# A change to a kernel

A Trainium2 kernel in Tile for eight cores. Each change is traced through the code before it is run; then its result is given, and at the end why.

## The inputs

From the reference program:

~~~python
D_MODEL = 1024
BATCH = 1
SEQ = 1024
DEPTH = 1
DEC_BATCH = 1
DEC_SEQ = 2048
PAST_LEN = 128
GRID_W = 64
N_MEM = 256
HEAD_DIM = 64
N_HEADS = 8
N_KV_HEADS = 2
ATTN_W = N_HEADS * HEAD_DIM
KV_W = N_KV_HEADS * HEAD_DIM
POOL_W = 256
POOL_WINDOWS = (2, 4, 8, 16)
POOL_GROUP = POOL_W // len(POOL_WINDOWS)
N_XHEADS = 4
XATTN_W = N_XHEADS * HEAD_DIM
MIX_W = POOL_W + ATTN_W + XATTN_W
IN_W = 2 * POOL_W + 2 * ATTN_W + 2 * KV_W + 2 * XATTN_W
Q_BLOCK = 128
ROPE_THETA = 10000.0
ROPE_PAIRS = HEAD_DIM // 4
EPS = 1e-6
kernel_name = "hybrid_pool_gqa_memory_encoder"
SPLITS = [int(i) for i in np.cumsum([POOL_W, POOL_W, ATTN_W, KV_W, KV_W, ATTN_W, XATTN_W])]
_drawn_inputs = setup_float32
def setup_float32(seed: int = 0) -> dict:
    key = jax.random.key(0)
    ks = jax.random.split(key, 16)
    f32 = jnp.float32
    def gain(k, shape):
        return 1.0 + 0.02 * jax.random.normal(k, shape, f32)
    return {
        "x_prompt": jax.random.normal(ks[0], (BATCH, SEQ, D_MODEL), f32),
        "x_sample": jax.random.normal(ks[1], (DEC_BATCH, DEC_SEQ, D_MODEL), f32),
        "mem_prompt": jax.random.normal(ks[2], (BATCH, N_MEM, D_MODEL), f32),
        "mem_sample": jax.random.normal(ks[3], (DEC_BATCH, N_MEM, D_MODEL), f32),
        "norm_pre": gain(ks[4], (DEPTH, D_MODEL)),
        "norm_post": gain(ks[5], (DEPTH, D_MODEL)),
        "w_in": jax.random.normal(ks[6], (DEPTH, D_MODEL, IN_W), f32) * D_MODEL ** -0.5,
        "pool_w": jax.random.normal(ks[7], (DEPTH, len(POOL_WINDOWS), POOL_GROUP, POOL_GROUP), f32) * POOL_GROUP ** -0.5,
        "pool_scale": 1.0 + 0.1 * jax.random.normal(ks[8], (DEPTH, POOL_W), f32),
        "q_norm": gain(ks[9], (DEPTH, HEAD_DIM)),
        "k_norm": gain(ks[10], (DEPTH, HEAD_DIM)),
        "mem_norm": gain(ks[11], (DEPTH, D_MODEL)),
        "w_mem_kv": jax.random.normal(ks[12], (DEPTH, D_MODEL, 2 * XATTN_W), f32) * D_MODEL ** -0.5,
        "w_out": jax.random.normal(ks[13], (DEPTH, MIX_W, D_MODEL), f32) * MIX_W ** -0.5,
    }
def setup_float32(seed=0):
    import zlib
    import numpy as np
    out = dict(_drawn_inputs(seed))
    spreads = {}
    factors = {'norm_pre': 2.757, 'norm_post': 3.824, 'q_norm': 8.0, 'k_norm': 8.0, 'mem_norm': 8.0}
    for name, (base, spread) in spreads.items():
        noise = np.random.default_rng([zlib.crc32(name.encode()), seed]).standard_normal(out[name].shape)
        drawn = base * np.exp(spread * noise) if base else spread * noise
        out[name] = __import__('jax').numpy.asarray(drawn.astype(out[name].dtype))
    for name, factor in factors.items():
        out[name] = (out[name] * factor).astype(out[name].dtype)
    return out
def setup_inputs():
    return {k: jnp.asarray(v).astype(jnp.bfloat16) for k, v in setup_float32(0).items()}
~~~

## The kernel

This version passes the check below.

~~~python
import numpy as np
import concourse.bass as bass
from concourse import mybir
from concourse.libnrt import get_dma_mask_from_physical, logical_to_physical_core_id, physical_to_logical_core_id
F32 = mybir.dt.float32
F16 = mybir.dt.float16
BF16 = mybir.dt.bfloat16
AF = mybir.ActivationFunctionType
OP = mybir.AluOpType
AX = mybir.AxisListType
GROUPS = [list(range(8))]
EPS = 1e-6
def input_shard_spec():
    ax = ("core_a", "core_b", "hbm")
    return {
        "mem_prompt": (None, ax, None),
        "mem_sample": (None, ax, None),
    }
def rope_tables():
    freqs = 10000.0 ** (-np.arange(16, dtype=np.float64) / 16)
    tab = np.zeros((8, 128, 3, 2, 64), np.float32)
    p = np.arange(128)
    for c in range(8):
        for j, t in enumerate((256 * c + p, 256 * c + 128 + p, 128 * c + p)):
            row = (t // 64)[:, None] * freqs
            col = (t % 64)[:, None] * freqs
            tab[c, :, j, 0] = np.concatenate([np.cos(row), np.cos(row), np.cos(col), np.cos(col)], 1)
            tab[c, :, j, 1] = np.concatenate([-np.sin(row), np.sin(row), -np.sin(col), np.sin(col)], 1)
    return tab.reshape(8, 128, 384)
def edge_tables():
    tab = np.ones((8, 128, 2, 5, 8), np.float32)
    for c in range(8):
        for half in range(2):
            for hi in range(2):
                w = (2, 4, 8, 16)[2 * half + hi]
                for e, (T, t0) in enumerate(((2048, 256 * c), (2048, 256 * c + 248), (1024, 128 * c), (1024, 128 * c + 120))):
                    t = t0 + np.arange(8)
                    cnt = np.clip(t + w // 2, 0, T) - np.clip(t - w // 2, 0, T)
                    tab[c, hi * 64:hi * 64 + 64, half, e] = w / cnt
                tab[c, hi * 64:hi * 64 + 64, half, 4] = 1.0 / w
    return tab.reshape(8, 128, 80)
def halo_masks():
    m = np.ones((8, 96, 1), np.float32)
    m[0, 64:72] = 0
    m[0, 80:88] = 0
    m[7, 72:80] = 0
    m[7, 88:96] = 0
    return m
U0, GP0, Q0, K0, GA0, QX0, GX0 = 0, 256, 512, 1024, 1280, 1792, 2048
TC = (8, 136, 280)
KP, VP, KM, VMEM = 0, 256, 388, 516
NT = 416
def mates(arm):
    node, phys = divmod(arm, 128)
    logical = physical_to_logical_core_id(phys, node)
    return [node * 128 + logical_to_physical_core_id(logical - logical % 8 + r, node, trn_type="TRN2") for r in range(8)]
def routes(arm):
    m = mates(arm)
    assert all(k // 8 == arm // 8 for k in m)
    return m.index(arm), m[0] % 128, get_dma_mask_from_physical(arm % 128, m[0] % 128)
def kernel(tc, ins, outs):
    nc = tc.nc
    xp, xs = ins["x_prompt"], ins["x_sample"]
    rope_d = nc.inline_tensor(rope_tables(), name="rope_tab")
    edge_d = nc.inline_tensor(edge_tables(), name="edge_tab")
    mask_d = nc.inline_tensor(halo_masks(), name="halo_mask")
    ident_d = nc.inline_tensor(np.eye(128, dtype=np.float16), name="ident_tab")
    from contextlib import ExitStack
    from itertools import chain
    es = ExitStack()
    with es:
        st = es.enter_context(tc.sbuf_pool(name="st", bufs=1))
        wk = es.enter_context(tc.sbuf_pool(name="wk", bufs=2))
        wk1 = es.enter_context(tc.sbuf_pool(name="wk1", bufs=1))
        pp = es.enter_context(tc.sbuf_pool(name="pp", bufs=6))
        wpool = tc.sbuf_pool(name="wpool", bufs=1)
        wp = wpool.__enter__()
        psA = es.enter_context(tc.psum_pool(name="psA", bufs=2))
        psB = es.enter_context(tc.psum_pool(name="psB", bufs=2))
        psC = es.enter_context(tc.psum_pool(name="psC", bufs=2))
        psD = es.enter_context(tc.psum_pool(name="psD", bufs=2))
        x_t = [st.tile([128, 1024], BF16, name=f"x{j}") for j in range(3)]
        x3 = st.tile([96, 1024], BF16, name="x3")
        ident = st.tile([128, 128], F16, name="ident")
        g18 = st.tile([18, 128], BF16, name="g18")
        nrm_qk = st.tile([128, 2, 64], BF16, name="nrm_qk")
        nc.scalar.dma_start(out=ident[:], in_=ident_d[:, :])
        nc.scalar.dma_start(out=g18[0:8, :], in_=ins["norm_pre"][0].rearrange("(a p) -> a p", p=128))
        nc.scalar.dma_start(out=g18[8:16, :], in_=ins["mem_norm"][0].rearrange("(a p) -> a p", p=128))
        nc.scalar.dma_start(out=g18[16:18, :], in_=ins["pool_scale"][0].rearrange("(a p) -> a p", p=128))
        nc.scalar.dma_start(out=nrm_qk[:, 1, :], in_=ins["k_norm"][0:1, :].broadcast_to([128, 64]))
        nc.scalar.dma_start(out=nrm_qk[:, 0, :], in_=ins["q_norm"][0:1, :].broadcast_to([128, 64]))
        pid = nc.sync.partition_id()
        nc.sync.dma_start(out=x_t[0][:], in_=xs[0, bass.ds(pid * 256, 128), :])
        nc.sync.dma_start(out=x_t[1][:], in_=xs[0, bass.ds(pid * 256 + 128, 128), :])
        w_in = wp.tile([128, 8, 2304], BF16, name="w_in")
        w_in_d = ins["w_in"][0].rearrange("(kt p) n -> p kt n", p=128)
        def load_w(c0, n):
            return nc.sync.dma_start(out=w_in[:, :, c0:c0 + n], in_=w_in_d[:, :, c0:c0 + n])
        load_w(K0, 256)
        rope = st.tile([128, 3, 2, 64], F32, name="rope")
        nc.sync.dma_start(out=rope[:].rearrange("p a b c -> p (a b c)"), in_=rope_d[bass.ds(pid, 1), :, :].rearrange("a p f -> (a p) f"))
        load_w(Q0, 512)
        load_w(GA0, 512)
        nc.sync.dma_start(out=x_t[2][:], in_=xp[0, bass.ds(pid * 128, 128), :])
        nc.sync.dma_start(out=x3[0:32, :], in_=ins["mem_prompt"][0])
        nc.sync.dma_start(out=x3[32:64, :], in_=ins["mem_sample"][0])
        nc.sync.dma_start(out=x3[64:72, :], in_=xp[0, bass.ds((pid * 128 + 1016) % 1024, 8), :])
        nc.sync.dma_start(out=x3[72:80, :], in_=xp[0, bass.ds((pid * 128 + 128) % 1024, 8), :])
        nc.sync.dma_start(out=x3[80:88, :], in_=xs[0, bass.ds((pid * 256 + 2040) % 2048, 8), :])
        nc.sync.dma_start(out=x3[88:96, :], in_=xs[0, bass.ds((pid * 256 + 256) % 2048, 8), :])
        mask = st.tile([96, 1], F32, name="mask")
        nc.sync.dma_start(out=mask[:], in_=mask_d[bass.ds(pid, 1), :, :].rearrange("a p f -> (a p) f"))
        w_mem = wp.tile([128, 8, 512], BF16, name="w_mem")
        pw = st.tile([128, 2, 128], BF16, name="pw")
        edge = st.tile([128, 2, 5, 8], F32, name="edge")
        w_out = st.tile([128, 8, 1024], BF16, name="w_out")
        gpost = st.tile([128, 1024], BF16, name="gpost")
        def order(later, earlier):
            tc.add_manual_dep(later.ins, earlier.ins.name, mybir.DependencyInfo(mybir.DependencyClass.NoSync, mybir.DependencyReason.DATA), reason="order")
        mark = {}
        def pin(matmul):
            if "st" in mark:
                order(matmul, mark["st"])
        def behind(send, *dmas):
            for dma in dmas:
                tc.add_manual_dep(dma.ins, send.ins.name, mybir.DependencyInfo(mybir.DependencyClass.Sync, mybir.DependencyReason.DATA), reason="send first")
        def loads2(send):
            load_x = load_w(QX0, 512)
            load_mem = nc.sync.dma_start(out=w_mem[:], in_=ins["w_mem_kv"][0].rearrange("(kt p) n -> p kt n", p=128))
            behind(send, load_x, load_mem, load_w(U0, 512))
        def loads3(send):
            pwd = ins["pool_w"][0].rearrange("(f b) c d -> b c f d", b=2)
            behind(
                send,
                nc.sync.dma_start(out=edge[:].rearrange("p a b c -> p (a b c)"), in_=edge_d[bass.ds(pid, 1), :, :].rearrange("a p f -> (a p) f")),
                *[nc.sync.dma_start(out=pw[b * 64:b * 64 + 64, :, b * 64:b * 64 + 64], in_=pwd[b]) for b in range(2)],
                nc.sync.dma_start(out=w_out[:], in_=ins["w_out"][0].rearrange("(kt p) n -> p kt n", p=128)),
                nc.sync.dma_start(out=gpost[:], in_=ins["norm_post"][0:1, :].broadcast_to([128, 1024])),
            )
        zero = st.tile([128, 512], F16, name="zero")
        nc.vector.memset(zero[:], 0.0)
        nhalf = st.tile([128, 16], F32, name="nhalf")
        nc.gpsimd.memset(nhalf[:], -0.5)
        warm = st.tile([128, 1], F32, name="warm")
        nc.gpsimd.memset(warm[:], 1.0)
        nc.gpsimd.tensor_tensor(warm[:], warm[:], nhalf[:, 0:1], OP.pow)
        nc.vector.memset(pw[:], 0.0)
        sS = st.tile([128, 512], F16, name="sS")
        sV = st.tile([128, 264], F16, name="sV")
        sP = st.tile([128, 772], F16, name="sP")
        nc.vector.memset(sS[:], 1.0)
        nc.vector.memset(sP[:, KP:VP], 1.0)
        nc.vector.memset(sP[:, VP:KM], 2.0)
        nc.vector.memset(sP[:, KM:772], 0.0)
        nc.vector.memset(sV[:], 2.0)
        GS = st.tile([128, 8, 512], F16, name="GS")
        GV = st.tile([128, 8, 264], F16, name="GV")
        GP = st.tile([128, 8, 772], F16, name="GP")
        QA = [st.tile([128, 4, 128], F16, name=f"QA{j}") for j in range(3)]
        QB = [st.tile([128, 4, 128], F16, name=f"QB{j}") for j in range(3)]
        for j in range(3):
            nc.vector.memset(QA[j][64:65, :, :], 0.0)
            nc.vector.memset(QB[j][0:64, :, :], 0.0)
        gT = st.tile([128, 18], F32, name="gT")
        fixed = tc.manual_schedule(engines={mybir.EngineType.PE, mybir.EngineType.Pool})
        fixed.__enter__()
        warmup = psC.tile([128, 512], F32, name="c")
        def keep_warm(n):
            for _ in range(n):
                nc.tensor.matmul(warmup[:], lhsT=zero[:, 0:128], rhs=zero[:], start=True, stop=True)
        keep_warm(9)
        ps = psC.tile([128, 512], F32, name="c")
        nc.tensor.matmul(ps[:, 0:18], lhsT=g18[:], rhs=ident[0:18, 0:18], start=True, stop=True)
        keep_warm(9)
        nc.vector.tensor_copy(gT[:], ps[:, 0:18])
        psch = st.tile([128, 2], F32, name="psch")
        nc.vector.tensor_scalar(psch[:], gT[:, 16:18], 0.5, None, OP.mult)
        swap = nrm_qk[:].rearrange("p a (x b i) -> p a x b i", x=2, b=2)
        tabs = [st.tile([128, 3, 2, 64], F32, name=f"tab{a}") for a in range(2)]
        hT = st.tile([128, 8, NT], F16, name="hT")
        memT = st.tile([128, 8, 64], F16, name="memT")
        def rstd_of(ssq, n, scale, rows=128, tag="rstd"):
            v = wk.tile([128, 16], F32, name="var_" + tag)
            var = nc.gpsimd.tensor_scalar(v[:rows, :n], ssq, scale, EPS, OP.mult, OP.add)
            if tag in mark:
                order(var, mark[tag])
            r = wk.tile([128, 16], F32, name=tag)
            mark["pow"] = nc.gpsimd.tensor_tensor(r[:rows, :n], v[:rows, :n], nhalf[:rows, :n], OP.pow)
            return r
        def prep(j):
            x, rows = (x_t[j], 128) if j < 3 else (x3, 96)
            junk = wk1.tile([128, 1024], BF16, name="junk")
            ssq = wk.tile([128, 1], F32, name="ssq")
            square = nc.scalar.activation(junk[:rows, :], x[:rows, :], AF.Square, accum_out=ssq[:rows, :])
            if j > 1:
                order(square, mark["sq"])
            yield
            r = rstd_of(ssq[:rows, :], 1, 1.0 / 1024, rows)
            if j == 3:
                nc.gpsimd.tensor_mul(r[:96, 0:1], r[:96, 0:1], mask[:])
            yield
            h = wk.tile([128, 1024], F16, name="h")
            scaled = nc.vector.tensor_scalar(h[:rows, :], x[:rows, :], r[:rows, 0:1], None, OP.mult)
            if j == 3:
                order(scaled, mark["h"])
            yield
            if j < 3:
                halves = [pool.tile([128, 4, 128], F16, name=tag) for pool, tag in ((psB, "b") if j == 2 else (psC, "c"), (psD, "d"))]
                pt = [halves[kt // 4][:, kt % 4, :] for kt in range(8)]
            else:
                whole = psC.tile([128, 8, 128], F16, name="c")
                pt = [whole[:, kt, 0:rows] for kt in range(8)]
            for kt in range(8):
                nc.tensor.transpose(pt[kt], h[:rows, kt * 128:kt * 128 + 128], ident[:rows, :rows])
            yield
            if j < 3:
                for kt in range(4, 8):
                    evac = nc.scalar.mul(hT[:, kt, TC[j]:TC[j] + 128], pt[kt], gT[:, kt:kt + 1])
                if j == 2:
                    mark["sq"] = evac
                mark["h"] = nc.vector.tensor_mul(hT[:, 0:4, TC[j]:TC[j] + 128], halves[0][:], gT[:, 0:4].unsqueeze(2).broadcast_to([128, 4, 128]))
            else:
                nc.vector.tensor_mul(memT[:], whole[:, :, 0:64], gT[:, 8:16].unsqueeze(2).broadcast_to([128, 8, 64]))
                for src, dst in ((64, 272), (72, 408), (80, 0), (88, 264)):
                    nc.vector.tensor_mul(hT[:, :, dst:dst + 8], whole[:, :, src:src + 8], gT[:, 0:8].unsqueeze(2).broadcast_to([128, 8, 8]))
            yield
        def idle(n):
            for _ in range(n):
                yield
        def tok_mm(ps, j, c0, n):
            for kt in range(8):
                nc.tensor.matmul(ps, lhsT=hT[:, kt, TC[j]:TC[j] + 128], rhs=w_in[:, kt, c0:c0 + n], start=kt == 0, stop=kt == 7)
        def rope_apply(out, z, j, a, nh, eng):
            sq = wk.tile([128, nh * 64], F32, name="sq_%d" % a)
            nc.scalar.activation(sq[:, :nh * 64], z, AF.Square)
            yield
            ss = wk.tile([128, 16], F32, name=f"ss{a}")
            nc.vector.tensor_reduce(ss[:, :nh], sq[:, :nh * 64].rearrange("p (h d) -> p h d", d=64), AX.X, OP.add)
            r = rstd_of(ss[:, :nh], nh, 1.0 / 64, tag=f"rstd_h{a}")
            yield
            t1 = wk.tile([128, nh * 64], F32, name="t1_%d" % a)
            t2 = wk.tile([128, nh * 64], F32, name="t2_%d" % a)
            if eng is nc.gpsimd:
                zs = wk1.tile([128, 512], F32, name="zs")
                nc.scalar.copy(zs[:], z)
                z = zs[:]
            zv = z.rearrange("p (h d) -> p h d", d=64)
            z5 = z.rearrange("p (h x b i) -> p h x b i", x=2, b=2, i=16)
            t15 = t1[:, :nh * 64].rearrange("p (h d) -> p h d", d=64)
            t25 = t2[:, :nh * 64].rearrange("p (h x b i) -> p h x b i", x=2, b=2, i=16)
            C = tabs[a][:, j, 0, :].unsqueeze(1).broadcast_to([128, nh, 64])
            S = tabs[a][:, j, 1, :].rearrange("p (x b i) -> p x b i", x=2, b=2)
            first = eng.tensor_mul(t15, zv, C)
            if eng is nc.gpsimd:
                order(first, mark["pow"])
            yield
            for b in range(2):
                second = eng.tensor_mul(t25[:, :, :, b, :], z5[:, :, :, 1 - b, :],
                                        S[:, :, b, :].unsqueeze(1).broadcast_to([128, nh, 2, 16]))
                if eng is nc.gpsimd:
                    order(second, mark["pow"])
            yield
            eng.tensor_add(t1[:, :nh * 64], t1[:, :nh * 64], t2[:, :nh * 64])
            last = eng.tensor_mul(out, t15, r[:, :nh].unsqueeze(2).broadcast_to([128, nh, 64]))
            if eng is nc.gpsimd:
                mark["rstd_h0"] = last
            elif nh == 8:
                mark["q0"] = last
            yield
        def kv(j, pool, tag):
            ps = pool.tile([128, 512], F32, name=tag)
            tok_mm(ps[:, 0:256], j, K0, 256)
            kr = wk.tile([128, 128], F16, name="kr")
            yield
            yield from rope_apply(kr[:].rearrange("p (h d) -> p h d", d=64), ps[:, 0:128], j, 1, 2, nc.vector)
            yield from idle(1 if j < 2 else 2)
            if j < 2:
                vdst = sV[:, j * 132:j * 132 + 132]
                ka, kb = sS[0:64, j * 128:j * 128 + 128], sS[64:128, 256 + j * 128:256 + j * 128 + 128]
            else:
                vdst = sP[:, VP:VP + 132]
                ka, kb = sP[0:64, 0:128], sP[64:128, 128:256]
            pt = psC.tile([128, 128], F16, name="c")
            nc.tensor.transpose(pt[:], kr[:], ident[:])
            yield
            nc.vector.tensor_copy(ka, pt[0:64, :])
            moved = nc.scalar.copy(kb, pt[64:128, :])
            if j == 1:
                mark["sq"] = moved
            nc.scalar.copy(vdst.rearrange("p (h d) -> p h d", d=66)[:, :, 0:64], ps[:, 128:256].rearrange("p (h d) -> p h d", d=64))
            yield
        def memkv():
            ps = psC.tile([128, 512], F32, name="c")
            for f in range(2):
                for kt in range(8):
                    nc.tensor.matmul(ps[:, f * 64:f * 64 + 64], lhsT=w_mem[:, kt, f * 128:f * 128 + 128], rhs=memT[:, kt, :], start=kt == 0, stop=kt == 7)
                yield
            nc.scalar.copy(sP[:, KM:KM + 128], ps[:, 0:128])
            ps2 = psC.tile([128, 512], F32, name="c")
            for kt in range(8):
                nc.tensor.matmul(ps2[0:64, 0:256], lhsT=memT[:, kt, :], rhs=w_mem[:, kt, 256:512], start=kt == 0, stop=kt == 7)
            yield
            nc.scalar.copy(sP[0:64, VMEM:VMEM + 256], ps2[0:64, 0:256])
            yield
        def gather(dst, src, stream):
            with tc.collective(replica_groups=GROUPS, shared_outs=[dst[:]], sems=1, stream=stream) as cc:
                (recv,) = cc.sems
                inc = cc.remote_dma_broadcast_einops(dst[:], src[:], remote_sem=recv, repeat="R p f -> S p R f")
                cc.wait_inc(recv, inc, acquire=[dst[:]])
            return cc.last_trigger
        def qproj(j, pool, tag, eng):
            ps = pool.tile([128, 512], F32, name=tag)
            for kt in range(8):
                nc.tensor.matmul(ps[:], lhsT=hT[:, kt, TC[j]:TC[j] + 128], rhs=w_in[:, kt, Q0:Q0 + 512], start=kt == 0, stop=kt == 7)
                if kt % 2:
                    yield
            qr = wk.tile([128, 4, 2, 64], F16, name="qr")
            yield from rope_apply(qr[:].rearrange("p a b d -> p b a d"), ps[:], j, 0, 8, eng)
            yield from idle(8 if j == 2 else 6)
            pt = psA.tile([128, 4, 128], F16, name="a") if j == 0 else psC.tile([128, 4, 128], F16, name="c")
            for p in range(4):
                turned = nc.tensor.transpose(pt[:, p, :], qr[:, p, :, :].rearrange("p b d -> p (b d)"), ident[:])
                if j == 2:
                    order(turned, mark["mm"])
            yield
            nc.scalar.copy(QA[j][0:64, :, :], pt[0:64, :, :])
            (nc.vector.tensor_copy if j == 0 else nc.scalar.copy)(QB[j][64:128, :, :], pt[64:128, :, :])
            yield
        gate = [st.tile([128, 768], F16, name=f"gate{j}") for j in range(3)]
        def silu2(out, z, n, split=False):
            if split:
                t = wk.tile([128, 512], F16, name="tanh16")
                zs = wk.tile([128, 512], F16, name="z16")
                order(nc.scalar.activation(t[:, :n], z, AF.Tanh, scale=0.5), mark["sq"])
                nc.scalar.copy(zs[:, :n], z)
                yield
                nc.scalar.add(t[:, :n], t[:, :n], 1.0)
                yield
                order(nc.vector.tensor_mul(out, t[:, :n], zs[:, :n]), mark["h"])
            else:
                t = wk.tile([128, 512], F32, name="tanh")
                nc.scalar.activation(t[:, :n], z, AF.Tanh, scale=0.5)
                yield
                order(nc.vector.scalar_tensor_tensor(out, t[:, :n], 1.0, z, OP.add, OP.mult), mark["q0"])
        def gates(j, c0, n, o):
            ps = psC.tile([128, 512], F32, name="c")
            for kt in range(8):
                pin(nc.tensor.matmul(ps[:, 0:n], lhsT=hT[:, kt, TC[j]:TC[j] + 128], rhs=w_in[:, kt, c0:c0 + n], start=kt == 0, stop=kt == 7))
                if kt % 2:
                    yield
            yield from silu2(gate[j][:, o:o + n], ps[:, 0:n], n, j > 0)
            yield
        QX = st.tile([128, 2, NT], F16, name="QX")
        def feat_mm(ps, c0):
            for kt in range(8):
                pin(nc.tensor.matmul(ps[:, 0:NT], lhsT=w_in[:, kt, c0:c0 + 128], rhs=hT[:, kt, :], start=kt == 0, stop=kt == 7))
                if kt % 2:
                    yield
        def qx():
            for f in range(2):
                ps = psB.tile([128, 512], F32, name="b")
                for c, n in ((8, 256), (280, 128)):
                    for kt in range(8):
                        nc.tensor.matmul(ps[:, c:c + n], lhsT=w_in[:, kt, QX0 + f * 128:QX0 + f * 128 + 128], rhs=hT[:, kt, c:c + n], start=kt == 0, stop=kt == 7)
                        if kt % 4 == 3:
                            yield
                for c, n in ((8, 256), (280, 128)):
                    nc.scalar.mul(QX[:, f, c:c + n], ps[:, c:c + n], 0.125)
                yield
        mixP = st.tile([128, 2, NT], F16, name="mixP")
        pools = {}
        def pool(f):
            ps = psC.tile([128, 512], F32, name="c")
            yield from feat_mm(ps, GP0 + f * 128)
            gp = wk.tile([128, NT], F16, name="gp")
            yield from silu2(gp[:], ps[:, 0:NT], NT)
            yield
            ps = psC.tile([128, 512], F32, name="c")
            yield from feat_mm(ps, U0 + f * 128)
            u = wk.tile([128, NT], F32, name="u")
            nc.scalar.copy(u[:], ps[:, 0:NT])
            yield
            s = wk.tile([128, NT], F32, name="s0")
            nc.gpsimd.tensor_add(s[:, 1:NT], u[:, 0:NT - 1], u[:, 1:NT])
            lo, hi = 1, NT
            if f == 0:
                s2 = wk.tile([128, NT], F32, name="s1")
                nc.gpsimd.tensor_add(s2[64:128, 2:NT - 1], s[64:128, 1:NT - 2], s[64:128, 3:NT])
                yield
                nc.gpsimd.tensor_copy(s[64:128, 2:NT - 1], s2[64:128, 2:NT - 1])
            else:
                s2 = wk.tile([128, NT], F32, name="s1")
                nc.gpsimd.tensor_add(s2[:, 2:NT - 1], s[:, 1:NT - 2], s[:, 3:NT])
                yield
                s = wk.tile([128, NT], F32, name="s0")
                nc.gpsimd.tensor_add(s[:, 4:NT - 3], s2[:, 2:NT - 5], s2[:, 6:NT - 1])
                s2 = wk.tile([128, NT], F32, name="s1")
                yield
                nc.gpsimd.tensor_add(s2[64:128, 8:NT - 8], s[64:128, 4:NT - 12], s[64:128, 12:NT - 4])
                nc.gpsimd.tensor_copy(s[64:128, 8:NT - 8], s2[64:128, 8:NT - 8])
            for e, c in enumerate((8, 256, 280, 400)):
                nc.gpsimd.tensor_mul(s[:, c:c + 8], s[:, c:c + 8], edge[:, f, e, :])
            yield
            pools[f] = pool_out(f, s, u, gp)
        def pool_out(f, s, u, gp):
            d = wk.tile([128, NT], F16, name="d")
            order(nc.vector.scalar_tensor_tensor(d[:, 8:408], s[:, 8:408], edge[:, f, 4, 0:1], u[:, 8:408], OP.mult, OP.subtract), mark["max"])
            yield
            ps = psC.tile([128, 512], F32, name="c")
            order(nc.tensor.matmul(ps[:, 8:408], lhsT=pw[:, f, :], rhs=d[:, 8:408], start=True, stop=True), mark["st"])
            yield
            nc.vector.scalar_tensor_tensor(mixP[:, f, 8:408], ps[:, 8:408], psch[:, f:f + 1], gp[:, 8:408], OP.mult, OP.mult)
            yield
        nk = (16, 16, 8)
        def keys(j, b, kt):
            if j < 2:
                r, i = kt // 2, kt % 2
                k = GS[0:65, r, i * 128:i * 128 + 128] if b == 0 else GS[:, r, 256 + i * 128:256 + i * 128 + 128]
                v = GV[:, r, i * 132 + b * 66:i * 132 + b * 66 + 65]
            else:
                k = GP[0:65, kt, 0:128] if b == 0 else GP[:, kt, 128:256]
                v = GP[:, kt, VP + b * 66:VP + b * 66 + 65]
            return k, v
        def keys4(j, b, c):
            if j < 2:
                return GS[0:65, 2 * c:2 * c + 2, 0:256] if b == 0 else GS[:, 2 * c:2 * c + 2, 256:512]
            return GP[0:65, 4 * c:4 * c + 4, 0:128] if b == 0 else GP[:, 4 * c:4 * c + 4, 128:256]
        def maxes():
            post = []
            for j in range(3):
                nch = nk[j] // 4
                for b in range(2):
                    Q = QA[j][0:65] if b == 0 else QB[j][:]
                    mx = wk.tile([128, 4, 4], F32, name="mx")
                    for h in range(4):
                        for c in range(nch):
                            if j + b == 0 and c % 2:
                                ps = psD.tile([128, 512], F32, name="d")
                            else:
                                ps = psA.tile([128, 512], F32, name="a")
                            mark["mm"] = nc.tensor.matmul(ps[:], lhsT=Q[:, h, :], rhs=keys4(j, b, c), start=True, stop=True)
                            top = nc.vector.reduce_max(mx[:, h, c:c + 1], ps[:], AX.X)
                            mark["max"] = top
                            if j + b + h == 0 and c < 2:
                                order(top, mark["h"])
                            yield
                            if post:
                                next(post[0], None) or post.pop()
                    post.append(max_row(j, b, mx[:, :, 0:nch]))
            for _ in post[0]:
                yield
        def max_row(j, b, mx):
            mneg = wk.tile([128, 4], F16, name="mneg")
            nc.vector.tensor_reduce(mneg[:], mx, AX.X, OP.max, negate=True)
            for _ in range(2):
                yield True
            ps = psA.tile([128, 512], F32, name="a")
            for h in range(4):
                nc.tensor.matmul(ps[0:65, h * 128:h * 128 + 128], lhsT=mneg[:, h:h + 1].broadcast_to([128, 65]), rhs=ident[:], start=True, stop=True)
            if b == 0:
                nc.scalar.copy(QA[j][64:65, :, :].rearrange("p h q -> p (h q)"), ps[64:65, :])
            else:
                nc.scalar.copy(QB[j][0:1, :, :].rearrange("p h q -> p (h q)"), ps[0:1, :])
            rows.add((j, b))
            yield True
        mixT = [st.tile([128, 6, 128], F16, name=f"mixT{j}") for j in range(3)]
        def attend():
            todo = [(j, b, kt) for j in range(3) for b in range(2) for kt in range(nk[j])]
            ready, ends = [], []
            acc = None
            def scores(j, b, kt):
                assert (j, b) in rows
                Q = QA[j][0:65] if b == 0 else QB[j][:]
                ps = psB.tile([128, 512], F32, name="b")
                mark["st"] = nc.tensor.matmul(ps[:], lhsT=keys(j, b, kt)[0], rhs=Q.rearrange("p h q -> p (h q)"), start=True, stop=True)
                P = pp.tile([128, 4, 128], F16, name="P")
                nc.scalar.activation(P[:].rearrange("p h q -> p (h q)"), ps[:], AF.Exp)
                ready.append(P)
            scores(*todo[0])
            scores(*todo[1])
            for i, (j, b, kt) in enumerate(todo):
                if kt == 0:
                    acc = psD.tile([128, 4, 65], F32, name="d")
                    nc.tensor.matmul(acc[:].rearrange("p h d -> p (h d)"), lhsT=zero[:, 0:128], rhs=zero[:, 0:260], start=True, stop=False, skip_group_check=True)
                if i + 2 < len(todo):
                    scores(*todo[i + 2])
                P = ready.pop(0)
                for h in range(4):
                    nc.tensor.matmul(acc[:, h, :], lhsT=P[:, h, :], rhs=keys(j, b, kt)[1], start=False, stop=kt == nk[j] - 1, skip_group_check=True)
                if ends:
                    next(ends[0], None) or ends.pop()
                if kt == nk[j] - 1:
                    ends.append(finish(j, b, acc))
                yield
            for _ in ends[0]:
                yield
        done = set()
        rows = set()
        def finish(j, b, acc):
            rs = wk.tile([128, 4], F32, name="rs")
            nc.vector.reciprocal(rs[:], acc[:, :, 64])
            mix = wk.tile([128, 4, 64], F16, name="mix")
            nc.vector.tensor_mul(mix[:], acc[:, :, 0:64], rs[:].unsqueeze(2).broadcast_to([128, 4, 64]))
            nc.vector.tensor_mul(mix[:], mix[:], gate[j][:, b * 256:b * 256 + 256].rearrange("p (h d) -> p h d", d=64))
            yield True
            pt = psD.tile([128, 2, 128], F16, name="d")
            for i in range(2):
                nc.tensor.transpose(pt[:, i, :], mix[:, 2 * i:2 * i + 2, :].rearrange("p h d -> p (h d)"), ident[:])
            nc.vector.tensor_copy(mixT[j][:, 2 * b:2 * b + 2, :], pt[:])
            done.add((j, b))
            yield True
        VM = st.tile([128, 2, 2, 256], F16, name="VM")
        def mem_values():
            for q in range(4):
                for s in range(2):
                    src = GP[32 * s:32 * s + 32, :, VMEM:VMEM + 256].rearrange("p (t q) f -> p t q f", q=4)[:, :, q, :]
                    nc.sync.dma_start(out=VM[32 * q:32 * q + 32, s, :, :], in_=src)
        def memattn(j):
            s = 1 if j < 2 else 0
            mneg = wk.tile([128, 4], F32, name="mnegx")
            l = wk.tile([128, 4], F32, name="l")
            P = wk1.tile([128, 4, 256], F16, name="Px")
            for h in range(4):
                f, o = h // 2, h % 2 * 64
                ps = psC.tile([128, 512], F32, name="c")
                pin(nc.tensor.matmul(ps[:, 0:256], lhsT=QX[o:o + 64, f, TC[j]:TC[j] + 128],
                                     rhs=GP[o:o + 64, :, KM + f * 64 + s * 32:KM + f * 64 + s * 32 + 32], start=True, stop=True))
                nc.vector.tensor_reduce(mneg[:, h:h + 1], ps[:, 0:256], AX.X, OP.max, negate=True)
                nc.scalar.activation(P[:, h, :], ps[:, 0:256], AF.Exp, bias=mneg[:, h:h + 1], accum_out=l[:, h:h + 1])
                yield
            pt = psC.tile([128, 8, 128], F16, name="c")
            for h in range(4):
                for t in range(2):
                    nc.tensor.transpose(pt[:, 2 * h + t, :], P[:, h, t * 128:t * 128 + 128], ident[:])
            yield
            PT = wk1.tile([128, 8, 128], F16, name="PT")
            nc.vector.tensor_copy(PT[:], pt[:])
            yield
            acc = psC.tile([128, 4, 64], F32, name="c")
            for h in range(4):
                for t in range(2):
                    nc.tensor.matmul(acc[:, h, :], lhsT=PT[:, 2 * h + t, :], rhs=VM[:, s, t, h * 64:h * 64 + 64], start=t == 0, stop=t == 1)
            yield
            rs = wk.tile([128, 4], F32, name="rsx")
            nc.vector.reciprocal(rs[:], l[:])
            nc.vector.tensor_scalar(rs[:], rs[:], 0.5, None, OP.mult)
            yield
            mix = wk.tile([128, 4, 64], F16, name="mixx")
            nc.vector.tensor_mul(mix[:], acc[:], rs[:].unsqueeze(2).broadcast_to([128, 4, 64]))
            nc.vector.tensor_mul(mix[:], mix[:], gate[j][:, 512:768].rearrange("p (h d) -> p h d", d=64))
            yield
            pt = psC.tile([128, 2, 128], F16, name="c")
            for i in range(2):
                nc.tensor.transpose(pt[:, i, :], mix[:, 2 * i:2 * i + 2, :].rearrange("p h d -> p (h d)"), ident[:])
            nc.vector.tensor_copy(mixT[j][:, 4:6, :], pt[:])
            yield
        def to_rank0(dsts, srcs, stream):
            engines = [routes(k) for k in range(512)]
            with tc.collective(replica_groups=GROUPS, shared_outs=[d[:] for d in dsts], sems=len(dsts), stream=stream) as cc:
                for arm in tc.SwitchCoreId([mybir.EngineType.Pool]):
                    rank, home, mask = engines[int(arm)]
                    for recv, dst, src in zip(cc.sems, dsts, srcs):
                        cc.remote_dma_fused([bass.RemoteDMATransfer(
                            dma_engine_mask=mask, srcs=[src],
                            dsts=[bass.Dst(dst[:, rank, :], rid=arm.pa.rid, pnc=home % 8, write_sem=recv.sem)])])
                    if rank == 0:
                        for recv, dst in zip(cc.sems, dsts):
                            cc.wait_inc(recv, sum(bin(routes(m)[2]).count("1") for m in mates(int(arm))), acquire=[dst[:]])
        def outproj(j, pool, tag):
            ps = [pool.tile([128, 512], F32, name=tag) for _ in range(2)]
            order = (0, 1, 6, 7, 2, 3, 4, 5)
            def part(i, n):
                kt = order[i]
                lhsT = mixP[:, kt, TC[j]:TC[j] + 128] if kt < 2 else mixT[j][:, kt - 2, :]
                pin(nc.tensor.matmul(ps[n][:], lhsT=lhsT, rhs=w_out[:, kt, n * 512:n * 512 + 512], start=i == 0, stop=i == 7))
            for i in range(6):
                part(i, 0)
                part(i, 1)
                yield
            ssq = wk.tile([128, 2], F32, name="ssqy")
            junk = wk1.tile([128, 1024], BF16, name="junk")
            for n in range(2):
                part(6, n)
                part(7, n)
                nc.scalar.activation(junk[:, 0:512], ps[n][:], AF.Square, accum_out=ssq[:, n:n + 1])
                yield
            v = wk.tile([128, 2], F32, name="var_y")
            nc.gpsimd.tensor_scalar(v[:, 0:1], ssq[:, 0:1], 1024 * EPS, None, OP.add)
            nc.gpsimd.tensor_scalar(v[:, 1:2], ssq[:, 1:2], v[:, 0:1], 1.0 / 1024, OP.add, OP.mult)
            r = wk.tile([128, 1], F32, name="rstd_y")
            nc.gpsimd.tensor_tensor(r[:], v[:, 1:2], nhalf[:, 0:1], OP.pow)
            yield
            y = wk.tile([128, 1024], F16, name="y")
            ob = wk.tile([128, 1024], BF16, name="ob")
            parts = (slice(0, 256), slice(256, 1024)) if j == 2 else (slice(0, 1024),)
            hi = slice(512, 1024)
            nc.scalar.mul(y[:, hi], ps[1][:], r[:, 0:1])
            for c in (slice(0, 256), slice(256, 512)):
                nc.vector.scalar_tensor_tensor(y[:, c], ps[0][:, c], r[:, 0:1], gpost[:, c], OP.mult, OP.mult)
                nc.vector.tensor_add(ob[:, c], y[:, c], x_t[j][:, c])
            nc.vector.tensor_mul(y[:, hi], y[:, hi], gpost[:, hi])
            nc.vector.tensor_add(ob[:, hi], y[:, hi], x_t[j][:, hi])
            yield
            to_rank0(R[j], [ob[:, c] for c in parts], f"o{j}")
            if j < 2:
                dst = outs[1][0].rearrange("(r t p) f -> t p r f", t=2, p=128)[j]
            else:
                dst = outs[0][0].rearrange("(r p) f -> p r f", p=128)
            for n, c in enumerate(parts):
                nc.sync.dma_start(out=dst[:, :, c], in_=R[j][n][:], cond=pid < 1)
        def run(*gens):
            for g in gens:
                for _ in g:
                    pass
        def some(gen, n):
            for _ in range(n):
                next(gen)
        R = []
        top, att, tail = maxes(), attend(), outproj(2, psC, "c")
        q = [qproj(0, psB, "b", nc.vector), qproj(1, psB, "b", nc.gpsimd), qproj(2, psB, "b", nc.gpsimd)]
        ga = [gates(j, GA0, 512, 0) for j in range(3)]
        gx = [gates(j, GX0, 256, 512) for j in range(3)]
        kvs = [kv(0, psA, "a"), kv(1, psA, "a"), kv(2, psC, "c")]
        first = prep(0), prep(1)
        for _ in range(6):
            for g in first:
                next(g, None)
        nc.gpsimd.tensor_scalar(nrm_qk[:, 0, :], nrm_qk[:, 0, :], 0.125, None, OP.mult)
        for a in (1, 0):
            nc.gpsimd.tensor_mul(tabs[a][:, :, 0, :], rope[:, :, 0, :], nrm_qk[:, a, :].unsqueeze(1).broadcast_to([128, 3, 64]))
            tv = tabs[a][:, :, 1, :].rearrange("p j (x b i) -> p j x b i", x=2, b=2)
            rv = rope[:, :, 1, :].rearrange("p j (x b i) -> p j x b i", x=2, b=2)
            for b in range(2):
                nc.gpsimd.tensor_mul(tv[:, :, :, b, :], rv[:, :, :, b, :], swap[:, a, :, 1 - b, :].unsqueeze(1).broadcast_to([128, 3, 2, 16]))
        some(kvs[0], 1)
        some(kvs[1], 1)
        some(q[0], 3)
        run(kvs[0])
        some(q[0], 2)
        some(q[1], 1)
        run(kvs[1])
        send_k = gather(GS, sS, "s")
        some(q[1], 3)
        preps = prep(2), prep(3)
        some(q[0], 4)
        some(preps[0], 2)
        some(q[1], 2)
        send_v = gather(GV, sV, "v")
        order(send_v, send_k)
        loads2(send_v)
        loads3(send_v)
        some(preps[1], 2)
        some(ga[0], 4)
        some(ga[1], 1)
        run(q[0])
        some(preps[0], 1)
        some(ga[1], 1)
        run(preps[0])
        some(ga[1], 2)
        run(ga[0])
        def lane1():
            yield from q[1]
            yield from q[2]
            while "halo" not in done:
                yield
            yield from pool(0)
            yield from pool(1)
            yield from pools[0]
            yield from idle(4)
            yield from pools[1]
        def lane2():
            yield from ga[1]
            yield from ga[2]
            yield from qx()
            yield from kvs[2]
            yield from preps[1]
            done.add("halo")
            yield from memkv()
            gather(GP, sP, "p")
            mem_values()
            yield from gx[0]
            yield from gx[1]
            yield from memattn(0)
            yield from gx[2]
            yield from memattn(1)
        def lane3():
            wpool.__exit__(None, None, None)
            rp = es.enter_context(tc.sbuf_pool(name="rp", bufs=1, reuse_waits="tile"))
            R.extend([rp.tile([128, 8, 1024], BF16, name=f"R{j}")] for j in range(2))
            R.append([rp.tile([128, 8, n], BF16, name=f"R2_{n}") for n in (256, 768)])
            last = memattn(2)
            while (0, 1) not in done:
                next(last, None)
                yield
            yield from outproj(0, psC, "c")
            while (1, 1) not in done:
                next(last, None)
                yield
            yield from outproj(1, psA, "a")
            yield from last
            for _ in range(6):
                next(tail)
                yield
        def lanes():
            a, b = lane1(), lane2()
            live = [a, b]
            while live:
                for g in list(live):
                    try:
                        next(g)
                        yield
                    except StopIteration:
                        live.remove(g)
            yield from lane3()
        work, due = lanes(), 0.0
        for i in range(80 + 22):
            next(top, None)
            if i == 12:
                fixed.__exit__(None, None, None)
            if i >= 22:
                next(att, None)
                if i % 5 == 0:
                    next(top, None)
            due += 1.6 if i < 22 else 2.0
            while due >= 1:
                due -= 1
                if next(work, 0) == 0:
                    print('idle', i)
        run(top, work)
        run(att, tail)
~~~

## The check

Each version is built for the chip and then run in the instruction-level simulator with its race detector on. The run must end, and the outputs must be finite and agree with the reference within bounds. A version can fail by a data race, a semaphore race, a deadlock, NaN or inf, wrong values, a read of memory that it has not written, or a refusal by the build. The simulator fills memory that was never written with NaN and refuses most reads of bytes that still belong to an earlier tile. Tile gives a tile its slot at its first write; tiles of one tag take their slots in the order in which the code first writes them, while other ready work may be reordered; a deadlock over slots is found when the kernel is built.

## Change 1, to the kernel above

~~~diff
--- before.py
+++ after.py
@@ -516,20 +516,23 @@
                 for s in range(2):
                     src = GP[32 * s:32 * s + 32, :, VMEM:VMEM + 256].rearrange("p (t q) f -> p t q f", q=4)[:, :, q, :]
                     nc.sync.dma_start(out=VM[32 * q:32 * q + 32, s, :, :], in_=src)
-        def memattn(j):
+        def memattn(j, pool, tag):
             s = 1 if j < 2 else 0
             mneg = wk.tile([128, 4], F32, name="mnegx")
             l = wk.tile([128, 4], F32, name="l")
             P = wk1.tile([128, 4, 256], F16, name="Px")
-            for h in range(4):
-                f, o = h // 2, h % 2 * 64
-                ps = psC.tile([128, 512], F32, name="c")
-                pin(nc.tensor.matmul(ps[:, 0:256], lhsT=QX[o:o + 64, f, TC[j]:TC[j] + 128],
-                                     rhs=GP[o:o + 64, :, KM + f * 64 + s * 32:KM + f * 64 + s * 32 + 32], start=True, stop=True))
-                nc.vector.tensor_reduce(mneg[:, h:h + 1], ps[:, 0:256], AX.X, OP.max, negate=True)
-                nc.scalar.activation(P[:, h, :], ps[:, 0:256], AF.Exp, bias=mneg[:, h:h + 1], accum_out=l[:, h:h + 1])
-                yield
-            pt = psC.tile([128, 8, 128], F16, name="c")
+            for f in range(2):
+                ps = pool.tile([128, 2, 256], F32, name=tag)
+                for o in range(2):
+                    pin(nc.tensor.matmul(ps[:, o, :], lhsT=QX[o * 64:o * 64 + 64, f, TC[j]:TC[j] + 128],
+                                         rhs=GP[o * 64:o * 64 + 64, :, KM + f * 64 + s * 32:KM + f * 64 + s * 32 + 32], start=True, stop=True))
+                nc.vector.tensor_reduce(mneg[:, 2 * f:2 * f + 2], ps[:], AX.X, OP.max, negate=True)
+                yield
+                for o in range(2):
+                    h = 2 * f + o
+                    nc.scalar.activation(P[:, h, :], ps[:, o, :], AF.Exp, bias=mneg[:, h:h + 1], accum_out=l[:, h:h + 1])
+                yield
+            pt = pool.tile([128, 8, 128], F16, name=tag)
             for h in range(4):
                 for t in range(2):
                     nc.tensor.transpose(pt[:, 2 * h + t, :], P[:, h, t * 128:t * 128 + 128], ident[:])
@@ -537,7 +540,7 @@
             PT = wk1.tile([128, 8, 128], F16, name="PT")
             nc.vector.tensor_copy(PT[:], pt[:])
             yield
-            acc = psC.tile([128, 4, 64], F32, name="c")
+            acc = pool.tile([128, 4, 64], F32, name=tag)
             for h in range(4):
                 for t in range(2):
                     nc.tensor.matmul(acc[:, h, :], lhsT=PT[:, 2 * h + t, :], rhs=VM[:, s, t, h * 64:h * 64 + 64], start=t == 0, stop=t == 1)
@@ -550,7 +553,7 @@
             nc.vector.tensor_mul(mix[:], acc[:], rs[:].unsqueeze(2).broadcast_to([128, 4, 64]))
             nc.vector.tensor_mul(mix[:], mix[:], gate[j][:, 512:768].rearrange("p (h d) -> p h d", d=64))
             yield
-            pt = psC.tile([128, 2, 128], F16, name="c")
+            pt = pool.tile([128, 2, 128], F16, name=tag)
             for i in range(2):
                 nc.tensor.transpose(pt[:, i, :], mix[:, 2 * i:2 * i + 2, :].rearrange("p h d -> p (h d)"), ident[:])
             nc.vector.tensor_copy(mixT[j][:, 4:6, :], pt[:])
@@ -660,6 +663,9 @@
         some(ga[1], 2)
         run(ga[0])
         def lane1():
+            for _ in range(4):
+                next(q[2])
+                yield
             yield from q[1]
             yield from q[2]
             while "halo" not in done:
@@ -681,15 +687,15 @@
             mem_values()
             yield from gx[0]
             yield from gx[1]
-            yield from memattn(0)
+            yield from memattn(0, psC, "c")
             yield from gx[2]
-            yield from memattn(1)
+            yield from memattn(1, psC, "c")
         def lane3():
             wpool.__exit__(None, None, None)
             rp = es.enter_context(tc.sbuf_pool(name="rp", bufs=1, reuse_waits="tile"))
             R.extend([rp.tile([128, 8, 1024], BF16, name=f"R{j}")] for j in range(2))
             R.append([rp.tile([128, 8, n], BF16, name=f"R2_{n}") for n in (256, 768)])
-            last = memattn(2)
+            last = memattn(2, psA, "a")
             while (0, 1) not in done:
                 next(last, None)
                 yield
~~~

### Trace

1. The diff, hunk by hunk.
 - `memattn(j, pool, tag)`: PSUM pool and tag become arguments.
 - Scores: four tiles `ps[:, 0:256]`, one per head, become two tiles `[128, 2, 256]` F32, each filled by two matmuls (`o` = 0 and 1). One reduce covers both heads, then two `Exp` activations run.
 - `pt`, `acc` and the last `pt` take `pool`/`tag`.
 - `lane1`: four steps of `q[2]` now come before the rest of `q[1]`.
 - Calls: `memattn(0)` and `memattn(1)` on psC "c"; `memattn(2)` on psA "a".

2. Sizes. `[128, 2, 256]` F32 is 2048 bytes per partition, exactly one bank. `pt` `[128, 8, 128]` F16 is 2048 bytes, and `acc` `[128, 4, 64]` F32 is 1024. Every psA and psC tile is at most one bank, so the four pools with `bufs=2` still take 8 banks. No space changes.

3. Reduce and exp. `nc.vector.tensor_reduce(mneg[:, 2 * f:2 * f + 2], ps[:], AX.X, OP.max, negate=True)` reduces the last axis of `[128, 2, 256]` to `[128, 2]`. For f=0 it writes columns 0 and 1; for f=1, columns 2 and 3. `h = 2 * f + o` reads the same column as bias and fills `l[:, h:h + 1]`. All four columns of `mneg`, `l` and `P` are written before use. There is one PSUM input on VectorE, and ScalarE reads the same bank afterwards; that order is a true dependence through `mneg`.

4. Accumulation bits. Does the second matmul's `start=True` spoil the first half? The Trainium skill's PSUM page says that `first_mm` clears bits over the bank and leaves the data. Both groups are one matmul with `start=True, stop=True`, so nothing accumulates afterwards into columns 0-255. The values survive.

5. Row tiles of the two score matmuls. For o=0 the operands are `QX[0:64, f, ...]` and `GP[0:64, ...]`: K=64 at partition 0, so row tile 0. For o=1 they are `QX[64:128, ...]` and `GP[64:128, ...]`: K=64 at partition 64, so row tile 64. Both outputs are `ps[:, o, :]` on partitions 0-127 of one bank, at bytes 0-1023 and 1024-2047. Is anything placed between them?
 The loop issues o=0 and then o=1 with no other statement between. `pin` only adds a NoSync edge from `mark["st"]`, an earlier matmul; it does not link the pair. The columns are disjoint, so no data dependence exists, and both instructions are on TensorE, where Tile supplies queue order only.

6. Is queue order enough? Matmuls complete in program order, but the TensorE page describes matmuls on distinct row groups as running concurrently, starting about 4 ns apart. With 256 moving columns each streams for over 100 ns, so the two overlap almost entirely. The PSUM page says that different row tiles may not access one bank at the same time, that software must order them, and that such writes into one bank × quadrant raise `PSUM_COLLISION` at 4 or more fp32 columns per matmul. Here there are 256 columns and all four quadrants.
 In the version before, each head had its own `ps` from psC with `bufs=2`, so heads 0 and 1 wrote different banks; head 2 reused a slot only after head 0's reduce and exp had read it. The merge removes that separation, and no wait replaces it.

7. Could another matmul fall between the pair? After `i == 12` the PE order is open, so the scheduler might insert an `attend` matmul. Nothing requires it. The pair occurs 2 times per call over 3 calls, 6 places, each unprotected. A pool switch does not help, because both halves lie in one tile whichever pool it comes from.

8. Other matmuls sharing a bank in this function. The `P` transposes use all 128 partitions of `P`, and the `acc` matmuls use K=128 with `PT` and `VM`. These are full-height and share one row tile, so the concern stops at the scores.

9. `lane1` hoist. Before it, `q[1]` has had 1+3+2 = 6 steps: four matmul steps, the square and the rstd. Its next step copies `ps` to `zs`. `q[2]` takes exactly four steps, ending at the kt=7 yield. Does its psB tile deadlock? First writes in tag "b" are q0, q1, prep(2), q2. `run(q[0])` and `run(preps[0])` have ended, so the prep slot frees after evacuation. Should the slot instead be that of q1, its release needs only ScalarE's square and `zs` copy, which wait on no later matmul. No cycle appears. `hT` for j=2 comes from `run(preps[0])`, and `qr` and the rope tiles are still first written in the order q1, q2.

10. Does the delay break `maxes`? `q[1]` now finishes after 4+11 = 15 lane1 steps, at 0.8 per iteration about i=19. `maxes` reaches j=1 only after 32 chunks, near i=30. `q[2]` ends after 30 steps as before. The QA/QB writes stay ahead of their reads in the code.

11. psA in `lane3`. `memattn(2)` needs only one psA slot at a time, while `outproj(1, psA, "a")` takes two. A held score tile is released by VectorE and ScalarE work needing no new psA slot, so the outproj tiles obtain theirs. `yield from last` precedes the `tail` steps, so `mixT[2][:, 4:6, :]` is written before outproj(2) reads it.

12. Weighing. Shapes, values, slots and the moved `q[2]` steps all close. What remains is two K=64 matmuls on row tiles 0 and 64 writing one PSUM bank with no ordering, first met in `memattn(0)` and repeated in every call. The expected failure is a PSUM bank conflict reported as a race. The residual doubt is whether that pair happens to be separated in the schedule.

Verdict before the run: it fails with a data race (chance of passing: 20 in 100).

### Result

The version failed with a data race.

~~~text
concourse.bass_interp.WorkerRaceCondition: Worker process crashed during simulation: 7 (exit code 1)
Worker 7 raised bass_rust.PsumBankConflict: PSUM bank conflict (core 6): PE WRITE(c_1255) and the earlier PE WRITE(c_1255) both use PSUM bank 4, partitions 0-31, and nothing orders them: the earlier instruction is PE instruction #978 and engine PE is only synchronized with PE instructions through #942. PSUM collision: two Tensor Engine matmuls from different row tiles (stationary operands at SBUF partitions 0 and 64, tiling mode 64x128) write the same PSUM bank quadrant (partitions 0-127 and 0-127) without ordering. The PE array runs different row tiles of one tiling mode concurrently; on trn2 [cut]
Prior Instruction I-1256 :  PE Matmult wait:S[DMAHOSTGEN1_88]>=32 out=[dt.float32@c_1255_set:[[512, 128], [1, 256]]] in=[dt.float16@GP_176_set+420:[[6176, 64], [772, 8], [1, 32]], dt.float16@QX_223_set+8:[[832, 64], [1, 128]]] start_tensor_calc=True stop_tensor_calc=True tile_size=(64, 128) tile_position=(0, 0) ldweights=False  layer=timed_kernel
Current Instruction I-1257 :  PE Matmult out=[dt.float32@c_1255_set+256:[[512, 128], [1, 256]]] in=[dt.float16@GP_176_set+395684:[[6176, 64], [772, 8], [1, 32]], dt.float16@QX_223_set+53256:[[832, 64], [1, 128]]] start_tensor_calc=True stop_tensor_calc=True tile_size=(64, 128) tile_position=(64, 0) ldweights=False  update:S[PE_88]+=2 layer=timed_kernel
Prior Instruction Traceback:
File "kernel.py", line 734, in kernel
if next(work, 0) == 0:
File "kernel.py", line 717, in lanes
next(g)
File "kernel.py", line 690, in lane2
yield from memattn(0, psC, "c")
File "kernel.py", line 527, in memattn
pin(nc.tensor.matmul(ps[:, o, :], lhsT=QX[o * 64:o * 64 + 64, f, TC[j]:TC[j
~~~

## Trying a fix

Steps 5 and 6 found this fault. The prior write I-1256, at position (64-row tile) 0, is `o=0`; the current one I-1257, at position 64 and output offset +256, is `o=1`. Both write `c_1255`, bank 4. The repair gives each shared tile one row tile.

~~~diff
--- before.py
+++ after.py
@@ -522,14 +522,14 @@
             l = wk.tile([128, 4], F32, name="l")
             P = wk1.tile([128, 4, 256], F16, name="Px")
-            for f in range(2):
+            for o in range(2):
                 ps = pool.tile([128, 2, 256], F32, name=tag)
-                for o in range(2):
-                    pin(nc.tensor.matmul(ps[:, o, :], lhsT=QX[o * 64:o * 64 + 64, f, TC[j]:TC[j] + 128],
+                for f in range(2):
+                    pin(nc.tensor.matmul(ps[:, f, :], lhsT=QX[o * 64:o * 64 + 64, f, TC[j]:TC[j] + 128],
                                          rhs=GP[o * 64:o * 64 + 64, :, KM + f * 64 + s * 32:KM + f * 64 + s * 32 + 32], start=True, stop=True))
-                nc.vector.tensor_reduce(mneg[:, 2 * f:2 * f + 2], ps[:], AX.X, OP.max, negate=True)
-                yield
-                for o in range(2):
+                nc.vector.tensor_reduce(mneg[:, 2 * o:2 * o + 2], ps[:], AX.X, OP.max, negate=True)
+                yield
+                for f in range(2):
                     h = 2 * f + o
-                    nc.scalar.activation(P[:, h, :], ps[:, o, :], AF.Exp, bias=mneg[:, h:h + 1], accum_out=l[:, h:h + 1])
+                    nc.scalar.activation(P[:, h, :], ps[:, f, :], AF.Exp, bias=mneg[:, 2 * o + f:2 * o + f + 1], accum_out=l[:, h:h + 1])
                 yield
             pt = pool.tile([128, 8, 128], F16, name=tag)
~~~

Each score tile now holds heads `o` and `2 + o`, both from one row tile, so queue order suffices. `mneg` runs in (o, f) order and its bias index matches; `P` and `l` stay indexed by head. Tiles, bytes and the four yields are unchanged. The remaining risk is a later fault in `memattn(2)` on psA or in the moved `q[2]` steps, hidden until now; slot deadlocks at least would have shown at the build. Chance of passing: 88 in 100.

The patched version passed the check.

The run confirms that both score matmuls of each tile can share a bank when they use one row tile; the patched version was not run on a chip. The patch cures the fault without adding order inside a pair, and keeps the merged reduce. It gives up only the pairing of heads by `f`, so `mneg` is no longer in head order. The `q[2]` hoist and the psA calls passed with it, but neither was tested alone.

## Why change 1 failed

The Trainium skill's PSUM page gives the deciding rule: different row tiles of one tiling mode may not write one bank quadrant unordered. Tile supplies only queue order between two successive TensorE accesses to one tile. Before the change each head had its own `ps`, so two row tiles met either in distinct banks or after a release wait on the earlier tile's readers.

The fault is not one of the simulator alone: that skill page measured error 1004 on trn2 at 4 or more fp32 columns per matmul, and here there are 256.

The trace in hindsight. Steps 5 and 6 decided it.

Step 6 overstates one point, "wrote different banks": the old loop yielded between heads, and `lane1`'s `pool` also takes psC "c" tiles, so two heads could get the same slot. Which case arose is not shown by any run.

The recounts hold: 6 pairs, 15 and 30 `lane1` steps, 32 chunks before `j=1`.

The message does not say whether another matmul fell between the reported pair, the doubt of steps 7 and 12; it says that nothing orders them. The adjacent ids alone would not show that, since they do not give the schedule. The patched version keeps the `q[2]` hoist and the psA calls, so the conclusions of steps 9 to 11 are borne out in the simulator.

To carry over. When matmuls are merged into one PSUM tile, compare the start partitions of their SBUF operands: K=64 matmuls at partitions 0 and 64, for example, are different row tiles. In one tiling mode they may not write one bank × quadrant unless a wait or an explicit drain orders them, even if their output columns are disjoint. Under Tile, a separate PSUM tile for each row tile keeps them apart.
